# A change to a kernel

A Trainium2 kernel in Tile. Each change is traced through the code before it is run; then its result is given, and at the end why.

## The inputs

From the reference program:

~~~python
D_MODEL = 2048
BATCH = 1
SEQ = 256
DEPTH = 1
DEC_BATCH = 8
DEC_SEQ = 4
PAST_LEN = 2048
PAGE_SIZE = 128
N_HEADS = 8
HEAD_DIM = D_MODEL // 16
ATTN_WIDTH = N_HEADS * HEAD_DIM
MOBA_BLOCK = 256
MOBA_TOPK = 3
Q_BLOCK = 16
ROPE_THETA = 500000.0
ROPE_DIM = HEAD_DIM // 4
GMLP_GROUPS = 8
GMLP_CHUNK = 128
GMLP_WIDTH = D_MODEL // 2
GMLP_GROUP_DIM = GMLP_WIDTH // GMLP_GROUPS
IN_WIDTH = 3 * ATTN_WIDTH + 2 * GMLP_WIDTH
FFN_HIDDEN = -(-8 * D_MODEL // (3 * 256)) * 256
PLE_DIM = 256
NORM_EPS = 1e-6
NEG_INF = -1e30
kernel_name = "moba_gmlp_gated_hybrid_step"
_drawn_inputs = setup_inputs
def setup_inputs(seed: int = 0) -> dict:
    key = jax.random.key(seed)
    ks = jax.random.split(key, 32)
    f32 = jnp.float32
    n_pages = PAST_LEN // PAGE_SIZE
    n_used = DEC_BATCH * n_pages
    n_pool = n_used + max(1, n_used // 4)
    def nrm(k, shape, scale):
        return jax.random.normal(k, shape, f32) * scale
    def gain(k, shape):
        return 1.0 + 0.05 * jax.random.normal(k, shape, f32)
    page_table = jax.random.permutation(ks[0], n_pool)[:n_used].reshape(DEC_BATCH, n_pages).astype(jnp.int32)
    return {
        "x_prompt": nrm(ks[1], (BATCH, SEQ, D_MODEL), 1.0),
        "x_sample": nrm(ks[2], (DEC_BATCH, DEC_SEQ, D_MODEL), 1.0),
        "cache_k": nrm(ks[3], (DEPTH, n_pool, PAGE_SIZE, N_HEADS, HEAD_DIM), 1.0),
        "cache_v": nrm(ks[4], (DEPTH, n_pool, PAGE_SIZE, N_HEADS, HEAD_DIM), 1.0),
        "page_table": page_table,
        "p_prompt": nrm(ks[5], (DEPTH, BATCH, SEQ, PLE_DIM), 1.0),
        "p_sample": nrm(ks[6], (DEPTH, DEC_BATCH, DEC_SEQ, PLE_DIM), 1.0),
        "g_pre_mix": gain(ks[7], (DEPTH, D_MODEL)),
        "w_in": nrm(ks[8], (DEPTH, D_MODEL, IN_WIDTH), D_MODEL ** -0.5),
        "g_vnorm": gain(ks[9], (DEPTH, GMLP_WIDTH)),
        "w_spatial": nrm(ks[10], (DEPTH, GMLP_GROUPS, GMLP_CHUNK, GMLP_CHUNK), GMLP_CHUNK ** -0.5),
        "b_spatial": 1.0 + 0.1 * jax.random.normal(ks[11], (DEPTH, GMLP_GROUPS, GMLP_CHUNK), f32),
        "w_a_out": nrm(ks[12], (DEPTH, ATTN_WIDTH, D_MODEL), ATTN_WIDTH ** -0.5),
        "w_b_out": nrm(ks[13], (DEPTH, GMLP_WIDTH, D_MODEL), GMLP_WIDTH ** -0.5),
        "w_gate": nrm(ks[14], (DEPTH, D_MODEL, 2 * D_MODEL), D_MODEL ** -0.5),
        "w_o": nrm(ks[15], (DEPTH, D_MODEL, D_MODEL), D_MODEL ** -0.5),
        "g_post_mix": gain(ks[16], (DEPTH, D_MODEL)),
        "g_pre_ffn": gain(ks[17], (DEPTH, D_MODEL)),
        "w_ffn_in": nrm(ks[18], (DEPTH, D_MODEL, 2 * FFN_HIDDEN), D_MODEL ** -0.5),
        "w_ffn_out": nrm(ks[19], (DEPTH, FFN_HIDDEN, D_MODEL), FFN_HIDDEN ** -0.5),
        "g_post_ffn": gain(ks[20], (DEPTH, D_MODEL)),
        "g_ple": gain(ks[21], (DEPTH, D_MODEL)),
        "w_ple_gate": nrm(ks[22], (DEPTH, D_MODEL, D_MODEL), D_MODEL ** -0.5),
        "w_ple": nrm(ks[23], (DEPTH, PLE_DIM, D_MODEL), PLE_DIM ** -0.5),
    }
def setup_inputs(seed=0):
    import zlib
    import numpy as np
    out = dict(_drawn_inputs(seed))
    spreads = {}
    factors = {'g_ple': 22.71}
    for name, (base, spread) in spreads.items():
        noise = np.random.default_rng([zlib.crc32(name.encode()), seed]).standard_normal(out[name].shape)
        drawn = base * np.exp(spread * noise) if base else spread * noise
        out[name] = __import__('jax').numpy.asarray(drawn.astype(out[name].dtype))
    for name, factor in factors.items():
        out[name] = (out[name] * factor).astype(out[name].dtype)
    return out
~~~

## The kernel

This version passes the check below.

~~~python
from contextlib import ExitStack
import numpy as np
import concourse.bass as bass
import concourse.tile as tile
from concourse import mybir
from concourse._compat import with_exitstack
F32 = mybir.dt.float32
F32R = mybir.dt.float32r
I32 = mybir.dt.int32
AF = mybir.ActivationFunctionType
ALU = mybir.AluOpType
AX = mybir.AxisListType
PSUM = bass.MemoryType.PSUM
D = 2048
KD = D // 128
SEQ = 256
NB = 8
NS = 4
PAST = 2048
PAGE = 128
NPG = PAST // PAGE
H = 8
HD = 128
TOPK = 3
BLK = 256
NBLK = PAST // BLK
NPOOL = 160
FF = 5632
PLE = 256
EPS = 1e-6
NEG = -1e30
T = SEQ + NB * NS
TS = NB * NS
SCALE = HD ** -0.5
GC = 256
QUADS = NPG // 4
WR, BIG, MAIN = 4, 3, 490.0
C_ID, C_G, C_OWN, C_L = 0, 128, 256, 256 + TS * NB
C_PERM = C_L + NBLK * NBLK
C_CAUS, C_COS, C_SIN = 0, 128, 128 + T
C_MIX = C_SIN + T
C_TRI, C_BD, C_R = 0, 128, 128 + NB
C_GM = C_R + TS
def constants():
    i = np.arange(128)
    t = np.arange(TS)
    part, h2, q = i // 8 % 4, i // 4 % 2, i % 4
    head = h2 * 4 + i // 32
    perm = np.zeros((128, C_PERM), np.float32)
    perm[:, C_ID:C_ID + 128] = np.eye(128)
    perm[:, C_G:C_G + 128] = (head[:, None] == head[None, :]) & (q[:, None] == q[None, :])
    for b in range(NB):
        ok = (part[:, None] == 0) & (t[None, :] // NS == b) & (t[None, :] % NS <= q[:, None])
        perm[:, C_OWN + b * TS:C_OWN + (b + 1) * TS] = np.where(ok, 0.0, NEG)
    n = np.arange(NBLK)
    perm[:, C_L:C_L + NBLK * NBLK] = (n[None, :] < n[:, None]).reshape(-1)
    c = np.zeros((128, C_MIX), np.float32)
    c[:, C_CAUS:C_CAUS + 128] = np.where(i[None, :] <= i[:, None], 0.0, NEG)
    m = np.zeros((128, C_GM), np.float32)
    m[:, C_TRI:C_TRI + 128] = (i[:, None] <= i[None, :])
    m[:TS, C_BD:C_BD + NB] = t[:, None] // NS == np.arange(NB)[None, :]
    m[:NS, C_R:C_R + TS] = np.arange(NS)[:, None] == t[None, :] % NS
    half = HD // 8
    e = (np.float32(-2.0) * np.arange(half, dtype=np.float32) / np.float32(2 * half)).astype(np.float32)
    freqs = np.power(np.float32(500000.0), e).astype(np.float32)
    pos = np.concatenate([np.arange(SEQ), PAST + t % NS]).astype(np.float32)
    ang = (pos[None, :] * freqs[:, None]).astype(np.float32)
    c[:2 * half, C_COS:C_COS + T] = np.tile(np.cos(ang), (2, 1))
    c[:2 * half, C_SIN:C_SIN + T] = np.concatenate([-np.sin(ang), np.sin(ang)])
    return perm, c, m
def drain(gen):
    for _ in gen:
        pass
def weave(a, ta, b, tb):
    pa = pb = 0.0
    while a or b:
        if a and (not b or pa * tb <= pb * ta):
            c = next(a, None)
            if c is None:
                a = None
            else:
                pa += c
                yield c
        else:
            c = next(b, None)
            if c is None:
                b = None
            else:
                pb += c
@with_exitstack
def tile_hybrid_step(ctx: ExitStack, tc: tile.TileContext, a: dict, o: list):
    nc = tc.nc
    y_p, y_s, kp_o, vp_o, ks_o, vs_o, gv_o = o
    perm = ctx.enter_context(tc.tile_pool(name="perm", bufs=1, side="left"))
    def pool(name, side):
        st = ExitStack()
        return st.enter_context(tc.tile_pool(name=name, bufs=1, side=side, reuse_waits="tile")), st
    p_h, end_h = pool("p_h", "left")
    p_kv, end_kv = pool("p_kv", "left")
    p_x0, end_x0 = pool("p_x0", "right")
    acc = ctx.enter_context(tc.tile_pool(name="acc", bufs=4, space=PSUM))
    aux = ctx.enter_context(tc.tile_pool(name="aux", bufs=3, space=PSUM))
    long = ctx.enter_context(tc.tile_pool(name="long", bufs=1, space=PSUM))
    cst = perm.tile([128, 128], F32, name="cst")
    nc.sync.dma_start(cst, a["c_perm"][:, :128])
    ident = cst
    x_tok = [p_x0.tile([128, D], F32, name=f"x{j}") for j in range(3)]
    xp = a["x_prompt"].rearrange("b s d -> (b s) d")
    xs = a["x_sample"].rearrange("b s d -> (b s) d")
    srcs = [(xp[0:128], 128), (xp[128:256], 128), (xs, TS)]
    for (src, n), t in zip(srcs, x_tok):
        nc.sync.dma_start(t[:n], src)
    gl = p_x0.tile([88, 128], F32, name="gl")
    for i, name in enumerate(["g_pre_mix", "g_post_mix", "g_pre_ffn", "g_post_ffn", "g_ple"]):
        nc.scalar.dma_start(gl[16 * i:16 * i + 16], a[name].rearrange("l (k p) -> (l k) p", p=128))
    nc.scalar.dma_start(gl[80:88], a["g_vnorm"].rearrange("l (k p) -> (l k) p", p=128))
    pt_sb = p_kv.tile([1, NB * NPG], I32, name="pt_sb")
    nc.scalar.dma_start(pt_sb, a["page_table"].rearrange("b n -> (b n)")[None, :])
    kcst = p_kv.tile([128, C_PERM - 128], F32, name="kcst")
    nc.scalar.dma_start(kcst, a["c_perm"][:, 128:])
    ones_d = perm.tile([128, 128], F32, name="ones_d")
    nc.vector.memset(ones_d, 1.0 / D)
    def bank(shape, name, pool=None, tag=None):
        return (pool or aux).tile(shape, F32, name=name, tag=tag or (pool or aux).name)
    gains = perm.tile([128, 88], F32, name="gains")
    gp = bank([128, 88], "gp")
    nc.tensor.transpose(gp, gl, ident[:88, :88])
    nc.vector.tensor_copy(gains, gp)
    g_pre, g_pm, g_pf, g_pof, g_pl, g_vn = (gains[:, 16 * i:min(16 * i + 16, 88)] for i in range(6))
    def rstd_of(dst, ms):
        nc.vector.tensor_scalar(dst, ms, EPS, None, op0=ALU.add)
        nc.vector.reciprocal(dst, dst)
        nc.scalar.activation(dst, dst, AF.Sqrt)
    hh = p_h.tile([128, KD, T], F32R, name="hh")
    hl = p_h.tile([128, KD, T], F32R, name="hl")
    for j, ((_, n), t) in enumerate(zip(srcs, x_tok)):
        st = p_x0.tile([128, 3], F32, name="st", bufs=3)
        for c in range(2):
            junk = perm.tile([128, 1024], F32, name="junk", tag="wl", bufs=3)
            nc.scalar.activation(junk[:n], t[:n, c * 1024:c * 1024 + 1024], AF.Square, accum_out=st[:n, c:c + 1])
        nc.vector.tensor_tensor(st[:n, 2:3], st[:n, 0:1], st[:n, 1:2], ALU.add)
        nc.vector.tensor_scalar(st[:n, 2:3], st[:n, 2:3], 1.0 / D, None, op0=ALU.mult)
        rstd_of(st[:n, 2:3], st[:n, 2:3])
        nc.vector.tensor_scalar(t[:n], t[:n], st[:n, 2:3], None, op0=ALU.mult)
    for k in range(KD):
        pt = bank([128, T], "pt")
        for j, ((_, n), t) in enumerate(zip(srcs, x_tok)):
            nc.tensor.transpose(pt[:, j * 128:j * 128 + n], t[:n, k * 128:k * 128 + 128], ident[:n, :n])
        nc.scalar.activation(hh[:, k], pt, AF.Copy, scale=g_pre[:, k:k + 1])
        nc.vector.scalar_tensor_tensor(hl[:, k], pt, g_pre[:, k:k + 1], hh[:, k], op0=ALU.mult, op1=ALU.subtract)
    end_x0.close()
    p_a, end_a = pool("p_a", "right")
    cm = p_a.tile([128, C_MIX], F32, name="cm")
    nc.scalar.dma_start(cm, a["c_mix"])
    def product(w, c0, ks, part, done, name):
        accs = [bank([128, T], f"{name}{t}", acc) for t in range(2)]
        n = len(ks)
        for k0 in range(0, n, 4):
            m = min(4, n - k0)
            raw = perm.tile([128, 4, GC], F32, name="wr", bufs=WR)
            r0 = ks[k0] * 128
            nc.sync.dma_start(raw[:, :m], w[r0:r0 + m * 128, c0:c0 + GC].rearrange("(k p) c -> p k c", p=128))
            wh = perm.tile([128, 4, GC], F32R, name="wh", bufs=3)
            wl = perm.tile([128, 4, GC], F32R, name="wl", tag="wl", bufs=3)
            nc.scalar.copy(wh[:, :m], raw[:, :m])
            nc.vector.tensor_tensor(wl[:, :m], raw[:, :m], wh[:, :m], ALU.subtract)
            for i in range(m):
                k = k0 + i
                xh, xl = part(k)
                for t in range(2):
                    c = slice(t * 128, t * 128 + 128)
                    nc.tensor.matmul(accs[t], wh[:, i, c], xh, start=k == 0, stop=False)
                    nc.tensor.matmul(accs[t], wh[:, i, c], xl, start=False, stop=False)
                    nc.tensor.matmul(accs[t], wl[:, i, c], xh, start=False, stop=k == n - 1)
            yield 0.74 * m
        done(accs)
        yield 0.0
    K16, K8 = list(range(16)), list(range(8))
    def hpart(k):
        return hh[:, k], hl[:, k]
    w_in = a["w_in"].rearrange("l k c -> (l k) c")
    w_gate = a["w_gate"].rearrange("l k c -> (l k) c")
    A = p_h.tile([128, H, T], F32, name="A")
    qT = A
    kT = p_a.tile([128, H, T], F32, name="kT")
    v_tok = p_a.tile([128, 2, H * HD], F32, name="v_tok")
    vo = p_kv.tile([TS, H * HD], F32, name="vo")
    cos = cm[:32, C_COS:C_COS + T][:, None, :].to_broadcast([32, 2, T])
    sin = cm[:32, C_SIN:C_SIN + T][:, None, :].to_broadcast([32, 2, T])
    swap = [(i + 16) % 32 for i in range(32)]
    def rope(dst, accs, h):
        for t in range(2):
            nc.scalar.copy(dst[:, h + t], accs[t])
        r = p_a.tile([32, 2, T], F32, name="rope", bufs=1)
        nc.vector.stream_shuffle(r, dst[:32, h:h + 2], swap)
        nc.vector.tensor_tensor(r, r, sin, ALU.mult)
        nc.vector.tensor_tensor(dst[:32, h:h + 2], dst[:32, h:h + 2], cos, ALU.mult)
        nc.vector.tensor_tensor(dst[:32, h:h + 2], dst[:32, h:h + 2], r, ALU.add)
    def to_tokens(src, dst, dst_s):
        pt = bank([128, 3, 128], "tt")
        for j in range(3):
            n = 128 if j < 2 else TS
            nc.tensor.transpose(pt[:n, j], src[:, j * 128:j * 128 + n], ident)
        nc.scalar.copy(dst, pt[:, 0:2])
        nc.vector.tensor_copy(dst_s, pt[:TS, 2])
    def rows(out_p):
        return out_p.rearrange("l b (j p) h d -> p (l b j) (h d)", p=128)
    def q_gen():
        for g in range(4):
            yield from product(w_in, g * GC, K16, hpart, lambda x, g=g: rope(qT, x, 2 * g), "q")
    qs = p_kv.tile([128, H, TS], F32, name="qs")
    ko = p_kv.tile([128, H, TS], F32, name="ko")
    def k_gen():
        def done(x, h):
            rope(kT, x, h)
            c = p_a.tile([128, 2, GC], F32, name="k_tok", bufs=2)
            cs = p_a.tile([TS, GC], F32, name="ks_tok", bufs=2)
            for t in range(2):
                to_tokens(kT[:, h + t], c[:, :, t * 128:t * 128 + 128], cs[:, t * 128:t * 128 + 128])
            nc.gpsimd.dma_start(rows(kp_o)[:, :, h * HD:h * HD + GC], c)
            nc.gpsimd.dma_start(ks_o.rearrange("l b s h d -> (l b s) (h d)")[:, h * HD:h * HD + GC], cs)
        for g in range(4):
            yield from product(w_in, H * HD + g * GC, K16, hpart, lambda x, g=g: done(x, 2 * g), "k")
        nc.gpsimd.tensor_copy(ko, kT[:, :, SEQ:])
    def v_gen():
        def done(x, h):
            for t in range(2):
                vT = p_a.tile([128, T], F32, name="vT", bufs=2)
                nc.scalar.copy(vT, x[t])
                c = slice((h + t) * HD, (h + t) * HD + HD)
                to_tokens(vT, v_tok[:, :, c], vo[:, c])
        for g in range(4):
            yield from product(w_in, 2 * H * HD + g * GC, K16, hpart, lambda x, g=g: done(x, 2 * g), "v")
        nc.gpsimd.dma_start(rows(vp_o), v_tok)
        nc.gpsimd.dma_start(vs_o.rearrange("l b s h d -> (l b s) (h d)"), vo)
    caus = cm[:, C_CAUS:C_CAUS + 128]
    def softmax2(s, n):
        st = p_a.tile([128, 4], F32, name="sm2", bufs=2)
        nc.vector.tensor_reduce(st[:, 0:2], s, axis=AX.X, op=ALU.max)
        nc.vector.tensor_tensor(s, s, st[:, 0:2][:, :, None].to_broadcast([128, 2, n]), ALU.subtract)
        nc.scalar.activation(s, s, AF.Exp)
        nc.vector.tensor_reduce(st[:, 2:4], s, axis=AX.X, op=ALU.add)
        nc.vector.reciprocal(st[:, 2:4], st[:, 2:4])
        nc.vector.tensor_tensor(s, s, st[:, 2:4][:, :, None].to_broadcast([128, 2, n]), ALU.mult)
    def prompt_gen():
        for h in range(0, H, 2):
            p0 = p_a.tile([128, 2, 128], F32, name="p0", bufs=1)
            p1 = p_a.tile([128, 2, 256], F32, name="p1", bufs=1)
            cb = caus[:, None, :].to_broadcast([128, 2, 128])
            s0 = bank([128, 2, 128], "s0")
            s1 = bank([128, 2, 256], "s1")
            for t in range(2):
                nc.tensor.matmul(s0[:, t], qT[:, h + t, 0:128], kT[:, h + t, 0:128], start=True, stop=True)
            for t in range(2):
                nc.tensor.matmul(s1[:, t], qT[:, h + t, 128:256], kT[:, h + t, 0:256], start=True, stop=True)
            nc.vector.scalar_tensor_tensor(p0, s0, SCALE, cb, op0=ALU.mult, op1=ALU.add)
            nc.scalar.activation(p1[:, :, 0:128], s1[:, :, 0:128], AF.Copy, scale=SCALE)
            nc.vector.scalar_tensor_tensor(p1[:, :, 128:256], s1[:, :, 128:256], SCALE, cb, op0=ALU.mult, op1=ALU.add)
            softmax2(p0, 128)
            softmax2(p1, 256)
            yield 2.8
            for t in range(2):
                tp = bank([128, 3, 128], "tp")
                nc.tensor.transpose(tp[:, 0], p0[:, t], ident)
                nc.tensor.transpose(tp[:, 1], p1[:, t, 0:128], ident)
                nc.tensor.transpose(tp[:, 2], p1[:, t, 128:256], ident)
                pT = p_a.tile([128, 3, 128], F32, name="pT", bufs=1)
                nc.vector.tensor_copy(pT, tp)
                ov = bank([128, 256], "ov")
                v0 = v_tok[:, 0, (h + t) * 128:(h + t + 1) * 128]
                v1 = v_tok[:, 1, (h + t) * 128:(h + t + 1) * 128]
                nc.tensor.matmul(ov[:, 0:128], v0, pT[:, 0], start=True, stop=True)
                nc.tensor.matmul(ov[:, 128:256], v0, pT[:, 1], start=True, stop=False)
                nc.tensor.matmul(ov[:, 128:256], v1, pT[:, 2], start=False, stop=True)
                nc.scalar.copy(A[:, h + t, 0:SEQ], ov)
            yield 2.0
    w_b = a["w_b_out"].rearrange("l k c -> (l k) c")
    late = {}
    def gmlp_gen():
        p_bb, late["end_bb"] = pool("p_bb", "right")
        p_g, end_g = pool("p_g", "right")
        late["p_bb"] = p_bb
        gm = p_g.tile([128, C_GM], F32, name="gm")
        nc.sync.dma_start(gm, a["c_gm"])
        wsp = p_g.tile([128, H, 128], F32, name="wsp", tag="vn")
        nc.sync.dma_start(wsp, a["w_spatial"].rearrange("l g t s -> t (l g) s"))
        brow = p_g.tile([H, 128], F32, name="brow")
        nc.sync.dma_start(brow, a["b_spatial"].rearrange("l g t -> (l g) t"))
        wst = p_g.tile([128, H, 128], F32, name="wst")
        tri = gm[:, C_TRI:C_TRI + 128][:, None, :].to_broadcast([128, 4, 128])
        for g in range(0, H, 4):
            tp = bank([128, 4, 128], "wt")
            for t in range(4):
                nc.tensor.transpose(tp[:, t], wsp[:, g + t], ident)
            nc.vector.tensor_tensor(wst[:, g:g + 4], tp, tri, ALU.mult)
        w4 = p_g.tile([NS, H, NS], F32, name="w4")
        nc.vector.tensor_copy(w4, wst[:NS, :, :NS])
        rp = bank([TS, H, NS], "rp")
        nc.tensor.matmul(rp, gm[:NS, C_R:C_R + TS], w4, start=True, stop=True)
        wr = p_g.tile([TS, H, NS], F32, name="w4r")
        nc.vector.tensor_copy(wr, rp)
        bd = p_g.tile([TS, H, NB, NS], F32, name="bd")
        for g in range(H):
            nc.vector.tensor_tensor(bd[:, g], wr[:, g][:, None, :].to_broadcast([TS, NB, NS]),
                                    gm[:TS, C_BD:C_BD + NB][:, :, None].to_broadcast([TS, NB, NS]), ALU.mult)
        bs = p_g.tile([H, NB, NS], F32, name="bs")
        nc.vector.tensor_copy(bs, brow[:, :NS][:, None, :].to_broadcast([H, NB, NS]))
        yield 2.0
        vg = p_bb.tile([128, H, T], F32, name="vg", tag="bb")
        st = p_g.tile([128, T], F32, name="lnst")
        s2 = p_g.tile([128, T], F32, name="lns2")
        def done_vg(x, h):
            for t in range(2):
                nc.scalar.activation(vg[:, h + t], x[t], AF.Gelu_apprx_tanh)
        for g in range(4):
            yield from product(w_in, 3 * H * HD + H * 128 + g * GC, K16, hpart, lambda x, g=g: done_vg(x, 2 * g), "g")
        def mean(src):
            ps = bank([128, T], "lnp")
            nc.tensor.matmul(ps, ones_d, src, start=True, stop=True)
            return ps
        nc.vector.tensor_reduce(st, vg.rearrange("p g t -> p t g"), axis=AX.X, op=ALU.add)
        m = mean(st)
        nc.scalar.mul(st, m, float(D // (H * 128)))
        nc.vector.tensor_tensor(vg, vg, st[:, None, :].to_broadcast([128, H, T]), ALU.subtract)
        for g in range(H):
            sq = p_g.tile([128, T], F32, name="lnsq", bufs=2)
            nc.scalar.activation(s2 if g == 0 else sq, vg[:, g], AF.Square)
            if g:
                nc.vector.tensor_tensor(s2, s2, sq, ALU.add)
        m = mean(s2)
        nc.scalar.mul(s2, m, float(D // (H * 128)))
        rstd_of(s2, s2)
        yield 2.0
        vn = p_g.tile([128, 2, H * 128], F32, name="vn", tag="vn")
        vns = p_g.tile([TS, H * 128], F32, name="vns")
        for g in range(H):
            nc.vector.scalar_tensor_tensor(vg[:, g], vg[:, g], g_vn[:, g:g + 1], s2, op0=ALU.mult, op1=ALU.mult)
            c = slice(g * 128, g * 128 + 128)
            to_tokens(vg[:, g], vn[:, :, c], vns[:, c])
            if g % 2:
                yield 0.8
        nc.gpsimd.dma_start(gv_o.rearrange("l b s c -> (l b s) c"), vns)
        bb = p_bb.tile([128, 2, H, T], F32R, name="bhl", tag="bb")
        late["bb"] = bb
        def sel(g):
            return ident[:H, g:g + 1].to_broadcast([H, 128])
        def done_u(x, h):
            for t in range(2):
                g = h + t
                u = p_g.tile([128, T], F32, name="u", bufs=2)
                nc.scalar.activation(u, x[t], AF.Gelu_apprx_tanh)
                sp = bank([128, T], "sp")
                for c in range(2):
                    cs = slice(c * 128, c * 128 + 128)
                    nc.tensor.matmul(sp[:, cs], vn[:, c, g * 128:g * 128 + 128], wst[:, g], start=True, stop=False)
                    nc.tensor.matmul(sp[:, cs], sel(g), brow, start=False, stop=True)
                nc.tensor.matmul(sp[:, SEQ:], vns[:, g * 128:g * 128 + 128], bd[:, g].rearrange("p b s -> p (b s)"),
                                 start=True, stop=False)
                nc.tensor.matmul(sp[:, SEQ:], sel(g), bs.rearrange("p b s -> p (b s)"), start=False, stop=True)
                nc.vector.tensor_tensor(u, u, sp, ALU.mult)
                nc.scalar.copy(bb[:, 0, g], u)
                nc.vector.tensor_tensor(bb[:, 1, g], u, bb[:, 0, g], ALU.subtract)
        for g in range(4):
            yield from product(w_in, 3 * H * HD + g * GC, K16, hpart, lambda x, g=g: done_u(x, 2 * g), "u")
        end_g.close()
    def gate_gen():
        p_t, late["end_t"] = pool("p_t", "right")
        late["p_t"] = p_t
        tb = p_t.tile([128, KD, T], F32, name="tb")
        bb = late["bb"]
        def done_b(x, g):
            for t in range(2):
                nc.scalar.copy(tb[:, 2 * g + t], x[t])
        def done_g(x, g):
            for t in range(2):
                m = 2 * g + t
                sg = p_t.tile([128, T], F32, name="sg", bufs=4)
                nc.scalar.activation(sg, x[t], AF.Sigmoid)
                nc.vector.tensor_tensor(tb[:, m], tb[:, m], sg, ALU.mult)
        def done_a(x, g):
            for t in range(2):
                nc.scalar.activation(ta[:, 2 * g + t], x[t], AF.Sigmoid)
        for g in range(8):
            yield from product(w_b, g * GC, K8, lambda k: (bb[:, 0, k], bb[:, 1, k]), lambda x, g=g: done_b(x, g), "b")
        ta = late["p_bb"].tile([128, KD, T], F32, name="ta", tag="bb")
        late["ta"], late["tb"] = ta, tb
        for g in range(8):
            yield from product(w_gate, D + g * GC, K16, hpart, lambda x, g=g: done_g(x, g), "gb")
        for g in range(8):
            yield from product(w_gate, g * GC, K16, hpart, lambda x, g=g: done_a(x, g), "ga")
    def main_gen():
        yield from v_gen()
        yield from prompt_gen()
        end_a.close()
        yield from gmlp_gen()
        yield from gate_gen()
    ck = a["cache_k"].rearrange("l n p h d -> (l n) p (h d)")
    cv = a["cache_v"].rearrange("l n p h d -> (l n) p (h d)")
    same = kcst[:, C_G - 128:C_G]
    own = kcst[:, C_OWN - 128:C_OWN - 128 + NB * TS].rearrange("p (b t) -> p b t", t=TS)
    before = kcst[:, C_L - 128:C_L - 128 + NBLK * NBLK].rearrange("p (n m) -> p n m", m=NBLK)
    inv = p_kv.tile([128, NB], F32, name="inv")
    qr = p_kv.tile([128, 4, H, TS], F32, name="qr")
    qb = [p_kv.tile([128, 32, 32], F32, name=f"qb{i}") for i in range(2)]
    qo = [p_kv.tile([128, H, 32], F32, name=f"qo{i}") for i in range(2)]
    mx = [p_kv.tile([128, 32], F32, name=f"mx{i}") for i in range(2)]
    P = [None] * NB
    issued = []
    def page_loads(src, b, t, dsts):
        with ExitStack() as st:
            if len(issued) >= 4:
                st.enter_context(tc.issue_after(issued[-4].ins))
            r = nc.sync.value_load(pt_sb[0:1, b * NPG + t:b * NPG + t + 1], min_val=0, max_val=NPOOL - 1)
        pg = src[bass.ds(r, 1)]
        for dst, view in dsts:
            d = nc.sync.dma_start(dst, view(pg))
        issued.append(d)
    def q_parts():
        for t in qb + qo + mx:
            nc.gpsimd.memset(t, 0.0)
        spread = p_kv.tile([128, 4, 4, 32], F32, name="spread", tag="page", bufs=3)
        nc.vector.tensor_copy(spread, ident.rearrange("p (d i) -> p d i", i=32)[:, :, None, :].to_broadcast([128, 4, 4, 32]))
        for half in range(2):
            ps = bank([128, 2, H, TS], "qrp")
            for i in range(2):
                dq = 2 * half + i
                nc.tensor.matmul(ps[:, i], spread[:, dq].rearrange("p a i -> p (a i)"),
                                 qs, start=True, stop=True)
            nc.scalar.copy(qr[:, 2 * half:2 * half + 2], ps)
    def pages(s):
        return s[:, :PAST // 4].rearrange("p (n j t) -> p n t j", t=4, j=32)
    def scores(b):
        Q = qb[b % 2].rearrange("p (h d g) c -> p h d g c", h=2, d=4)
        for part in range(4):
            r = slice(32 * part, 32 * part + 32)
            for h2 in range(2):
                c = 8 * part + 4 * h2
                nc.gpsimd.tensor_copy(Q[r, h2, :, :, c:c + 4], qr[r, :, 4 * h2:4 * h2 + 4, b * NS:b * NS + NS])
        sp = bank([128, NPG, 32], "scores", long)
        for quad in range(QUADS):
            kt = [p_kv.tile([128, 4, 512], F32, name="kt", tag="big", bufs=BIG) for _ in range(2)]
            for t in range(4):
                raw = p_kv.tile([128, H * HD], F32, name="page", bufs=3)
                page_loads(ck, b, 4 * quad + t, [(raw, lambda pg: pg.rearrange("o p c -> (o p) c"))])
                for h2 in range(2):
                    nc.vector.transpose(kt[h2][:, t], raw[:, 512 * h2:512 * h2 + 512])
                if t < 3:
                    yield 1.0
            for h2 in range(2):
                for dq in range(4):
                    for g in range(4):
                        nc.tensor.matmul(sp[32 * g:32 * g + 32, 4 * quad:4 * quad + 4], Q[:, h2, dq, g],
                                         kt[h2][:, :, 128 * g + 32 * dq:128 * g + 32 * dq + 32],
                                         start=h2 == 0 and dq == 0, stop=h2 == 1 and dq == 3)
            yield 1.0
        P[b] = p_kv.tile([128, PAST // 4 + TS], F32, name=f"P{b}")
        nc.scalar.activation(pages(P[b]), sp.rearrange("p (n t) j -> p n t j", t=4), AF.Copy, scale=SCALE)
    def softmax(b):
        s = P[b]
        w = qo[b % 2].rearrange("p (h g) c -> p h g c", h=2)
        q4 = qs[:, :, b * NS:b * NS + NS].rearrange("p (h g) q -> p h g q", h=2)
        for h2 in range(2):
            nc.gpsimd.tensor_copy(w[:, h2, :, 4 * h2:4 * h2 + 4], q4[:, h2])
        op = bank([128, TS], "own")
        for h2 in range(2):
            for g in range(4):
                nc.tensor.matmul(op[32 * g:32 * g + 32], w[:, h2, g], ko[:, 4 * h2 + g], start=h2 == 0, stop=h2 == 1)
        so = s[:, PAST // 4:]
        nc.vector.scalar_tensor_tensor(so, op, SCALE, own[:, b], op0=ALU.mult, op1=ALU.add)
        gp = p_kv.tile([128, QUADS, 4], F32, name="gpage", bufs=2)
        nc.vector.tensor_reduce(gp, pages(s), axis=AX.X, op=ALU.add)
        g = p_kv.tile([128, NBLK], F32, name="gate", bufs=2)
        nc.vector.tensor_reduce(g, gp.rearrange("p n (u v) -> p (n u) v", v=2), axis=AX.X, op=ALU.add)
        gs = bank([128, NBLK], "gsum")
        nc.tensor.matmul(gs, same, g, start=True, stop=True)
        nc.vector.tensor_copy(g, gs)
        gn = g[:, :, None].to_broadcast([128, NBLK, NBLK])
        gm = g[:, None, :].to_broadcast([128, NBLK, NBLK])
        gt = p_kv.tile([128, NBLK, NBLK], F32, name="gt")
        ge = p_kv.tile([128, NBLK, NBLK], F32, name="ge")
        nc.vector.tensor_tensor(gt, gm, gn, ALU.is_gt)
        nc.vector.tensor_tensor(ge, gm, gn, ALU.is_equal)
        nc.vector.tensor_tensor(ge, ge, before, ALU.mult)
        nc.vector.tensor_tensor(gt, gt, ge, ALU.add)
        pen = p_kv.tile([128, NBLK], F32, name="pen", bufs=2)
        nc.vector.tensor_reduce(pen, gt, axis=AX.X, op=ALU.add)
        nc.vector.tensor_scalar(gp.rearrange("p n (u v) -> p (n u) v", v=2), pen[:, :, None].to_broadcast([128, NBLK, 2]),
                                float(TOPK) - 0.5, NEG, op0=ALU.is_gt, op1=ALU.mult)
        nc.vector.tensor_tensor(pages(s), pages(s), gp[:, :, :, None].to_broadcast([128, QUADS, 4, 32]), ALU.add)
        m = mx[b % 2]
        nc.vector.tensor_reduce(m[:, 0:1], s, axis=AX.X, op=ALU.max)
        mt = p_kv.tile([128, 32], F32, name="mt", bufs=2)
        nc.vector.transpose(mt, m)
        mr = p_kv.tile([128, 8], F32, name="mr", bufs=2)
        nc.vector.tensor_reduce(mr, mt.rearrange("p (a k) -> p k a", k=8), axis=AX.X, op=ALU.max)
        nc.vector.tensor_scalar(mt.rearrange("p (a k) -> p a k", k=8), mr[:, None, :].to_broadcast([128, 4, 8]),
                                -1.0, None, op0=ALU.mult)
        nm = p_kv.tile([128, 32], F32, name="nm", bufs=2)
        nc.vector.transpose(nm, mt)
        rs = p_kv.tile([128, 1], F32, name="rs", bufs=2)
        nc.scalar.activation(s, s, AF.Exp, bias=nm[:, 0:1], accum_out=rs)
        rp = bank([128, 1], "rsum")
        nc.tensor.matmul(rp, same, rs, start=True, stop=True)
        nc.vector.reciprocal(inv[:, b:b + 1], rp)
    def weights_T(b):
        t = p_kv.tile([128, 1024], F32, name="pt", tag="page", bufs=3)
        pp = bank([128, QUADS, 128], "ptp")
        for quad in range(QUADS):
            nc.tensor.transpose(pp[:, quad], P[b][:, quad * 128:quad * 128 + 128], ident)
        po = bank([TS, 128], "pop")
        nc.tensor.matmul(po, P[b][:, PAST // 4:], ident, start=True, stop=True)
        nc.scalar.copy(t[:, 0:512], pp.rearrange("p n r -> p (n r)"))
        nc.scalar.copy(t[:TS, 512:640], po)
        nc.gpsimd.memset(t[:, 640:896], 0.0)
        return t
    def values(b, t):
        pT = t[:, 0:512].rearrange("p (n r) -> p n r", r=128)
        oa = bank([128, 2, HD], "values", long)
        vv = vo.rearrange("p (h g d) -> p h g d", h=2, d=HD)
        for g in range(4):
            nc.tensor.matmul(oa[32 * g:32 * g + 8], t[:TS, 512 + 32 * g:512 + 32 * g + 8], vv[:, :, g],
                             start=True, stop=False)
        for quad in range(QUADS):
            vt = [p_kv.tile([128, 2, H * HD], F32, name="vt", tag="big", bufs=BIG) for _ in range(2)]
            for i in range(4):
                page_loads(cv, b, 4 * quad + i, [
                    (vt[half][i::4], lambda pg, half=half: pg[:, half * 64:half * 64 + 64].rearrange(
                        "o (a j) c -> j (o a) c", j=32)) for half in range(2)])
                if i < 3:
                    yield 1.0
            for part in range(4):
                v = vt[part // 2][:, part % 2].rearrange("p (h g d) -> p h g d", h=2, d=HD)
                for g in range(4):
                    nc.tensor.matmul(oa[32 * g:32 * g + 8], pT[:, quad, 32 * g + 8 * part:32 * g + 8 * part + 8],
                                     v[:, :, g], start=False, stop=quad == QUADS - 1 and part == 3)
            yield 1.0
        ob = t[:, 640:896].rearrange("p (h d) -> p h d", h=2)
        for g in range(4):
            r = slice(32 * g, 32 * g + 8)
            if g % 2:
                nc.scalar.activation(ob[r], oa[r], AF.Copy, scale=inv[r, b:b + 1])
            else:
                nc.vector.tensor_scalar(ob[r], oa[r], inv[r, b:b + 1], None, op0=ALU.mult)
        at = bank([128, H, NS], "at")
        for h2 in range(2):
            pick = ident.rearrange("p (g r) -> p g r", r=32)[:, :, 4 * h2:4 * h2 + 4]
            nc.tensor.matmul(at[:, 4 * h2:4 * h2 + 4], ob[:, h2], pick, start=True, stop=True)
        nc.vector.tensor_copy(A[:, :, SEQ + b * NS:SEQ + b * NS + NS], at)
    def cache_gen():
        for b in range(NB):
            yield from scores(b)
            if b:
                softmax(b - 1)
        softmax(NB - 1)
        t = weights_T(0)
        for b in range(NB):
            nxt = weights_T(b + 1) if b < NB - 1 else None
            yield from values(b, t)
            t = nxt
    drain(q_gen())
    nc.gpsimd.tensor_copy(qs, qT[:, :, SEQ:])
    drain(k_gen())
    q_parts()
    drain(weave(main_gen(), MAIN, cache_gen(), 256.0))
    end_kv.close()
    ta, tb = late["ta"], late["tb"]
    p_ab, end_ab = pool("p_ab", "right")
    ah = p_ab.tile([128, H, T], F32R, name="ah")
    al = p_ab.tile([128, H, T], F32R, name="al")
    nc.scalar.copy(ah, A)
    nc.vector.tensor_tensor(al, A, ah, ALU.subtract)
    end_h.close()
    p_x, _x = pool("p_x", "left")
    x1 = p_x.tile([128, KD, T], F32, name="x1")
    p_m, end_m = pool("p_m", "left")
    mh = p_m.tile([128, KD, T], F32R, name="mh")
    ml = p_m.tile([128, KD, T], F32R, name="ml")
    mo_f = p_m.tile([128, KD, T], F32, name="mo_f")
    w_a = a["w_a_out"].rearrange("l k c -> (l k) c")
    def mix_gen():
        for g in range(8):
            def done(x):
                for t in range(2):
                    m = 2 * g + t
                    nc.vector.tensor_tensor(ta[:, m], ta[:, m], x[t], ALU.mult)
                    nc.vector.tensor_tensor(ta[:, m], ta[:, m], tb[:, m], ALU.add)
                    nc.scalar.copy(mh[:, m], ta[:, m])
                    nc.vector.tensor_tensor(ml[:, m], ta[:, m], mh[:, m], ALU.subtract)
            yield from product(w_a, g * GC, K8, lambda k: (ah[:, k], al[:, k]), done, "a")
    drain(mix_gen())
    end_ab.close()
    late["end_t"].close()
    late["end_bb"].close()
    p_xt, end_xt = pool("p_xt", "left")
    for c in range(4):
        xc = [p_xt.tile([128, 512], F32, name=f"xc{j}", bufs=2) for j in range(3)]
        for (src, n), t in zip(srcs, xc):
            nc.sync.dma_start(t[:n], src[:, c * 512:c * 512 + 512])
        for k in range(4):
            pt = bank([128, T], "pt")
            for j, ((_, n), t) in enumerate(zip(srcs, xc)):
                nc.tensor.transpose(pt[:, j * 128:j * 128 + n], t[:n, k * 128:k * 128 + 128], ident[:n, :n])
            nc.vector.tensor_copy(x1[:, 4 * c + k], pt)
    w_o = a["w_o"].rearrange("l k c -> (l k) c")
    p_n, end_n = pool("p_n", "right")
    ssq = {}
    def add_square(key, src):
        if key not in ssq:
            ssq[key] = p_n.tile([128, T], F32, name=f"ssq_{key}", tag="ssq", bufs=2)
            nc.scalar.activation(ssq[key], src, AF.Square)
        else:
            q = p_n.tile([128, T], F32, name="sq", bufs=3)
            nc.scalar.activation(q, src, AF.Square)
            nc.gpsimd.tensor_tensor(ssq[key], ssq[key], q, ALU.add)
    def norm_of(key):
        ps = bank([128, T], "nrm")
        nc.tensor.matmul(ps, ones_d, ssq[key], start=True, stop=True)
        r = p_n.tile([128, T], F32, name=f"r_{key}", tag="rstd", bufs=3)
        rstd_of(r, ps)
        return r
    def wo_done(x, g):
        for t in range(2):
            nc.scalar.copy(mo_f[:, 2 * g + t], x[t])
            add_square("mo", mo_f[:, 2 * g + t])
    for g in range(8):
        drain(product(w_o, g * GC, K16, lambda k: (mh[:, k], ml[:, k]), lambda x, g=g: wo_done(x, g), "o"))
    p_z, end_z = pool("p_z", "right")
    zh = p_z.tile([128, KD, T], F32R, name="zh")
    zl = p_z.tile([128, KD, T], F32R, name="zl")
    def residual(src, rstd, g_post, g_next, key):
        for m in range(KD):
            nc.vector.scalar_tensor_tensor(src[:, m], src[:, m], g_post[:, m:m + 1], rstd, op0=ALU.mult, op1=ALU.mult)
            nc.vector.tensor_tensor(x1[:, m], x1[:, m], src[:, m], ALU.add)
            nc.scalar.activation(zh[:, m], x1[:, m], AF.Copy, scale=g_next[:, m:m + 1])
            nc.vector.scalar_tensor_tensor(zl[:, m], x1[:, m], g_next[:, m:m + 1], zh[:, m],
                                           op0=ALU.mult, op1=ALU.subtract)
            add_square(key, x1[:, m])
    residual(mo_f, norm_of("mo"), g_pm, g_pf, "x1")
    end_xt.close()
    end_m.close()
    r2 = norm_of("x1")
    w_fi = a["w_ffn_in"].rearrange("l k c -> (l k) c")
    w_fo = a["w_ffn_out"].rearrange("l k c -> (l k) c")
    HT = FF // 128 // 2
    p_f, end_f = pool("p_f", "left")
    dh = p_f.tile([128, HT, T], F32R, name="dh", tag="dh")
    dl = p_f.tile([128, HT, T], F32R, name="dl")
    fo = p_f.tile([128, KD, T], F32, name="fo")
    def zpart(k):
        return zh[:, k], zl[:, k]
    for half in range(2):
        for g in range(HT // 2):
            c0 = half * HT * 128 + g * GC
            sg = [p_f.tile([128, T], F32, name="fs", bufs=4) for _ in range(2)]
            def done_a(x):
                for t in range(2):
                    nc.vector.tensor_tensor(sg[t], x[t], r2, ALU.mult)
                    nc.scalar.activation(sg[t], sg[t], AF.Silu)
                    nc.vector.tensor_tensor(sg[t], sg[t], r2, ALU.mult)
            def done_g(x):
                for t in range(2):
                    m = 2 * g + t
                    nc.vector.tensor_tensor(sg[t], sg[t], x[t], ALU.mult)
                    nc.scalar.copy(dh[:, m], sg[t])
                    nc.vector.tensor_tensor(dl[:, m], sg[t], dh[:, m], ALU.subtract)
            drain(product(w_fi, c0, K16, zpart, done_a, "fa"))
            drain(product(w_fi, FF + c0, K16, zpart, done_g, "fg"))
        def fo_done(x, g):
            for t in range(2):
                m = 2 * g + t
                if half == 0:
                    nc.scalar.copy(fo[:, m], x[t])
                else:
                    nc.vector.tensor_tensor(fo[:, m], fo[:, m], x[t], ALU.add)
                    add_square("fo", fo[:, m])
        ks = list(range(half * HT, half * HT + HT))
        for g in range(8):
            drain(product(w_fo, g * GC, ks, lambda k: (dh[:, k], dl[:, k]), lambda x, g=g: fo_done(x, g), "f"))
    pp_ = a["p_prompt"].rearrange("l b s c -> (l b s) c")
    ps_ = a["p_sample"].rearrange("l b s c -> (l b s) c")
    psrc = [(pp_[0:128], 128), (pp_[128:256], 128), (ps_, TS)]
    p_tok = [p_n.tile([128, PLE], F32, name=f"ptok{j}") for j in range(3)]
    for (src, n), t in zip(psrc, p_tok):
        nc.sync.dma_start(t[:n], src)
    ph = p_n.tile([128, 2, T], F32R, name="ph")
    pl = p_n.tile([128, 2, T], F32R, name="pl")
    for k in range(2):
        pt = bank([128, T], "pt")
        for j, ((_, n), t) in enumerate(zip(psrc, p_tok)):
            nc.tensor.transpose(pt[:, j * 128:j * 128 + n], t[:n, k * 128:k * 128 + 128], ident[:n, :n])
        nc.scalar.copy(ph[:, k], pt)
        nc.vector.tensor_tensor(pl[:, k], pt, ph[:, k], ALU.subtract)
    w_ple = a["w_ple"].rearrange("l k c -> (l k) c")
    w_pg = a["w_ple_gate"].rearrange("l k c -> (l k) c")
    le = p_f.tile([128, KD, T], F32, name="le", tag="dh")
    def le_done(x, g):
        for t in range(2):
            nc.scalar.copy(le[:, 2 * g + t], x[t])
    for g in range(8):
        drain(product(w_ple, g * GC, [0, 1], lambda k: (ph[:, k], pl[:, k]), lambda x, g=g: le_done(x, g), "le"))
    residual(fo, norm_of("fo"), g_pof, g_pl, "x2")
    r3 = norm_of("x2")
    outs = [y_p.rearrange("b s d -> (b s) d")[0:128], y_p.rearrange("b s d -> (b s) d")[128:256],
            y_s.rearrange("b s d -> (b s) d")]
    def pg_done(x, g):
        for t in range(2):
            m = 2 * g + t
            gt = p_f.tile([128, T], F32, name="pgt", tag="fs", bufs=4)
            nc.vector.tensor_tensor(gt, x[t], r3, ALU.mult)
            nc.scalar.activation(gt, gt, AF.Sigmoid)
            nc.vector.tensor_tensor(gt, gt, le[:, m], ALU.mult)
            nc.vector.tensor_tensor(x1[:, m], x1[:, m], gt, ALU.add)
        if g % 2 == 0:
            return
        for j in range(3):
            n = 128 if j < 2 else TS
            pt = bank([128, 512], "yt")
            for i in range(4):
                nc.tensor.transpose(pt[:n, i * 128:i * 128 + 128], x1[:, 2 * g - 2 + i, j * 128:j * 128 + n], ident)
            yt = p_n.tile([128, 512], F32, name="yt", bufs=3)
            nc.scalar.copy(yt[:n], pt[:n])
            nc.sync.dma_start(outs[j][:, (g // 2) * 512:(g // 2) * 512 + 512], yt[:n])
    for g in range(8):
        drain(product(w_pg, g * GC, K16, zpart, lambda x, g=g: pg_done(x, g), "pg"))
    for end in (end_f, _x, end_z, end_n):
        end.close()
_INS = ["x_prompt", "x_sample", "cache_k", "cache_v", "page_table", "p_prompt", "p_sample", "g_pre_mix", "w_in",
        "g_vnorm", "w_spatial", "b_spatial", "w_a_out", "w_b_out", "w_gate", "w_o", "g_post_mix", "g_pre_ffn",
        "w_ffn_in", "w_ffn_out", "g_post_ffn", "g_ple", "w_ple_gate", "w_ple"]
_OUTS = [(1, SEQ, D), (NB, NS, D), (1, 1, SEQ, H, HD), (1, 1, SEQ, H, HD), (1, NB, NS, H, HD), (1, NB, NS, H, HD),
         (1, NB, NS, H * 128)]
def kernel(**inputs):
    import concourse.bacc as _bacc
    from concourse.bass_utils import run_bass_kernel_spmd as _run
    nc = _bacc.Bacc("TRN2", target_bir_lowering=False, num_devices=1)
    c_perm, c_mix, c_gm = constants()
    given = {n: np.ascontiguousarray(inputs[n]) for n in _INS} | {"c_perm": c_perm, "c_mix": c_mix, "c_gm": c_gm}
    arrays, args = {}, {}
    for name, v in given.items():
        arrays[f"in_{name}"] = v
        args[name] = nc.dram_tensor(f"in_{name}", v.shape, mybir.dt.from_np(v.dtype), kind="ExternalInput").ap()
    outs = [nc.dram_tensor(f"out_{i}", s, F32, kind="ExternalOutput").ap() for i, s in enumerate(_OUTS)]
    with tile.TileContext(nc) as tc:
        tile_hybrid_step(tc, args, outs)
    r = _run(nc, [arrays], core_ids=[0])
    return tuple(r.results[0][f"out_{i}"] for i in range(len(_OUTS)))
~~~

## The check

Each version is built for the chip and then run in the instruction-level simulator with its race detector on. The run must end, and the outputs must be finite and agree with the reference within bounds. A version can fail by a data race, a semaphore race, a deadlock, NaN or inf, wrong values, a read of memory that it has not written, or a refusal by the build. The simulator fills memory that was never written with NaN and refuses most reads of bytes that still belong to an earlier tile. Tile gives a tile its slot at its first write; tiles of one tag take their slots in the order in which the code first writes them, while other ready work may be reordered; a deadlock over slots is found when the kernel is built.

## Change 1, to the kernel above

~~~diff
--- before.py
+++ after.py
@@ -34,7 +34,7 @@
 SCALE = HD ** -0.5
 GC = 256
 QUADS = NPG // 4
-WR, BIG, MAIN = 4, 3, 490.0
+WR, BIG, PG, PT, AUX, MAIN = 4, 4, 3, 1, 2, 440.0
 C_ID, C_G, C_OWN, C_L = 0, 128, 256, 256 + TS * NB
 C_PERM = C_L + NBLK * NBLK
 C_CAUS, C_COS, C_SIN = 0, 128, 128 + T
@@ -98,9 +98,9 @@
     p_h, end_h = pool("p_h", "left")
     p_kv, end_kv = pool("p_kv", "left")
     p_x0, end_x0 = pool("p_x0", "right")
-    acc = ctx.enter_context(tc.tile_pool(name="acc", bufs=4, space=PSUM))
-    aux = ctx.enter_context(tc.tile_pool(name="aux", bufs=3, space=PSUM))
-    long = ctx.enter_context(tc.tile_pool(name="long", bufs=1, space=PSUM))
+    acc = ctx.enter_context(tc.tile_pool(name="acc", bufs=6 - AUX, space=PSUM))
+    aux = ctx.enter_context(tc.tile_pool(name="aux", bufs=AUX, space=PSUM))
+    long = ctx.enter_context(tc.tile_pool(name="long", bufs=2, space=PSUM))
     cst = perm.tile([128, 128], F32, name="cst")
     nc.sync.dma_start(cst, a["c_perm"][:, :128])
     ident = cst
@@ -389,7 +389,6 @@
         for g in range(8):
             yield from product(w_gate, g * GC, K16, hpart, lambda x, g=g: done_a(x, g), "ga")
     def main_gen():
-        yield from v_gen()
         yield from prompt_gen()
         end_a.close()
         yield from gmlp_gen()
@@ -418,7 +417,7 @@
     def q_parts():
         for t in qb + qo + mx:
             nc.gpsimd.memset(t, 0.0)
-        spread = p_kv.tile([128, 4, 4, 32], F32, name="spread", tag="page", bufs=3)
+        spread = p_kv.tile([128, 4, 4, 32], F32, name="spread", tag="page", bufs=PG)
         nc.vector.tensor_copy(spread, ident.rearrange("p (d i) -> p d i", i=32)[:, :, None, :].to_broadcast([128, 4, 4, 32]))
         for half in range(2):
             ps = bank([128, 2, H, TS], "qrp")
@@ -440,7 +439,7 @@
         for quad in range(QUADS):
             kt = [p_kv.tile([128, 4, 512], F32, name="kt", tag="big", bufs=BIG) for _ in range(2)]
             for t in range(4):
-                raw = p_kv.tile([128, H * HD], F32, name="page", bufs=3)
+                raw = p_kv.tile([128, H * HD], F32, name="page", bufs=PG)
                 page_loads(ck, b, 4 * quad + t, [(raw, lambda pg: pg.rearrange("o p c -> (o p) c"))])
                 for h2 in range(2):
                     nc.vector.transpose(kt[h2][:, t], raw[:, 512 * h2:512 * h2 + 512])
@@ -453,7 +452,7 @@
                                          kt[h2][:, :, 128 * g + 32 * dq:128 * g + 32 * dq + 32],
                                          start=h2 == 0 and dq == 0, stop=h2 == 1 and dq == 3)
             yield 1.0
-        P[b] = p_kv.tile([128, PAST // 4 + TS], F32, name=f"P{b}")
+        P[b] = p_kv.tile([128, PAST // 4 + TS], F32, name=f"P{b}", tag="P", bufs=3)
         nc.scalar.activation(pages(P[b]), sp.rearrange("p (n t) j -> p n t j", t=4), AF.Copy, scale=SCALE)
     def softmax(b):
         s = P[b]
@@ -503,7 +502,7 @@
         nc.tensor.matmul(rp, same, rs, start=True, stop=True)
         nc.vector.reciprocal(inv[:, b:b + 1], rp)
     def weights_T(b):
-        t = p_kv.tile([128, 1024], F32, name="pt", tag="page", bufs=3)
+        t = p_kv.tile([128, 896], F32, name="pt", bufs=PT)
         pp = bank([128, QUADS, 128], "ptp")
         for quad in range(QUADS):
             nc.tensor.transpose(pp[:, quad], P[b][:, quad * 128:quad * 128 + 128], ident)
@@ -546,22 +545,33 @@
             pick = ident.rearrange("p (g r) -> p g r", r=32)[:, :, 4 * h2:4 * h2 + 4]
             nc.tensor.matmul(at[:, 4 * h2:4 * h2 + 4], ob[:, h2], pick, start=True, stop=True)
         nc.vector.tensor_copy(A[:, :, SEQ + b * NS:SEQ + b * NS + NS], at)
+    def by_fours(gens):
+        while gens:
+            for g in list(gens):
+                for _ in range(4):
+                    if next(g, None) is None:
+                        gens.remove(g)
+                        break
+                    yield 1.0
+    def first_gen():
+        for b in range(2):
+            yield from scores(b)
+            softmax(b)
     def cache_gen():
         for b in range(NB):
-            yield from scores(b)
-            if b:
-                softmax(b - 1)
-        softmax(NB - 1)
-        t = weights_T(0)
-        for b in range(NB):
-            nxt = weights_T(b + 1) if b < NB - 1 else None
-            yield from values(b, t)
-            t = nxt
+            t = weights_T(b)
+            gens = [values(b, t)]
+            if b + 2 < NB:
+                gens.append(scores(b + 2))
+            yield from by_fours(gens)
+            if b + 2 < NB:
+                softmax(b + 2)
     drain(q_gen())
     nc.gpsimd.tensor_copy(qs, qT[:, :, SEQ:])
     drain(k_gen())
     q_parts()
-    drain(weave(main_gen(), MAIN, cache_gen(), 256.0))
+    drain(weave(v_gen(), 47.0, first_gen(), 32.0))
+    drain(weave(main_gen(), MAIN, cache_gen(), 224.0))
     end_kv.close()
     ta, tb = late["ta"], late["tb"]
     p_ab, end_ab = pool("p_ab", "right")
~~~

### Trace

1. The hunks, in order.
- Constants: `BIG` 3 to 4; new `PG`=3, `PT`=1, `AUX`=2; `MAIN` 440.
- PSUM pools: `acc` stays at 6-2=4, `aux` goes from 3 to 2, `long` from 1 to 2.
- `main_gen` no longer starts with `v_gen()`.
- `spread` and `page` keep 3 slots under a new name.
- `P{b}` becomes tag "P" with 3 slots instead of eight tiles.
- `weights_T` leaves tag "page": width 896, own tag "pt", one slot.
- New `by_fours` and `first_gen`; `cache_gen` interleaves `values(b)` with `scores(b + 2)`; there are two weaves instead of one.

2. PSUM count. 4+2+2 = 8 banks of 2 KiB, as 4+3+1 was. The largest tiles are `[128, NPG, 32]` = 512 fp32 and `ptp` = 512 fp32, each exactly one bank. The Trainium skill gives 8 banks per partition, so the pools fit.

3. SBUF space. In `p_kv`, bytes per partition:
- pt_sb 512, kcst 448*4 = 1792, vo 4096, qs and ko 2048, inv 32, qr 4096, qb 8192, qo 2048, mx 256: 23072.
- big 4*8192 = 32768, page 12288, P 3*2176 = 6528, pt 3584: 55168.
- gpage 128, gate 64, gt and ge 512, pen 64, mt 256, mr 64, nm 256, rs 64 (32-byte padding): 1408.
- Sum 79648. The previous total was 78752, so growth is 896.

`perm`: 512+512+352+16384+12288+12288 = 42336. `p_h`: 18432*2+9216 = 46080. Left side: 168064.

Right side while `p_kv` is open:
- `p_a` is 2816+9216+8192+2304+4096+2048+2304+64+1024+2048+1536 = 35648.
- `p_bb` 18432 plus `p_g` (672+8192+512+4096+128+128+1024+128+1152+1152+2304+4096+2304 = 25888) is 44320.
- `p_bb` plus `p_t` (18432+4608) is 41472.

Peak 168064+44320 = 212384. The Trainium skill's SBUF page puts usable space at about 208 KiB, leaving a few hundred bytes. It fits, though narrowly; any further small reservation by the builder is not printed.

4. `by_fours` by hand. `values` yields after i=0,1,2 and again after the quad's matmuls: four per quad, 16 in all. `scores` yields after t=0,1,2 and after its matmuls: also four per quad, 16 in all. Trip 1 runs quad 0 of values, then quad 0 of scores; trip 4 runs quad 3 of each. In trip 5 `next` runs the tail (normalise, `at`, write to `A`), returns None, and the generator is removed; scores then writes `P[b+2]` and is removed. The loop walks `list(gens)`, so removal skips nothing. For b=6 and 7 only values is present. Every quad and tail runs once.

5. Could tag "big" deadlock with two users? In code order `vt` of a quad is fully consumed by `v[:, :, g]` matmuls before its fourth yield, and only then are the two `kt` written. At most two of four slots are live at any first write. Releases always point backwards in code order, so no cycle forms.

6. Tag "long". First trips: sp(0) and sp(1) occupy two slots and are emptied into P0 and P1. Then oa(0), sp(2); both tails precede oa(1), sp(3); finally oa(6), oa(7). Never more than two live. Does sp's `start=` clear oa's partial sums? `first_mm` clears one bank across written quadrants, and two live tiles sit in different banks. Inside oa, each g owns quadrant 32g and starts once. Inside sp, a quad's group ends before the next `start`. No sum is disturbed.

7. Tag "aux" with two slots. Places with two live: `s0`/`s1` in `prompt_gen`, both read before `yield 2.8`; `pp`/`po` in `weights_T`, both copied out with no yield between. `tp` is read into `pT` before `ov` is written. `op`, `gs`, `rp`, `at`, `sp` in `done_u`, `lnp`, `nrm` and `yt` are each read before the next is written. Nothing in aux lives across a yield, so weaving cannot put a third in between. `pp(b+1)` held while the single "pt" slot waits? That slot frees after `at(b)`, whose first write is earlier in the same tag's order. Hence it is released.

8. Tag "P" with three slots. `P[2]` comes in trip b=0, `P[3]` in trip 1 after P[0]'s last read in `weights_T(0)`; in the middle, `P[5]` in trip 3 follows `weights_T(2)`; `P[7]` in trip 5 follows `weights_T(4)`. Live tiles are P[b+1] and P[b+2] plus at most the one just read. Softmax(b) precedes `weights_T(b)` for each b: 0 and 1 in `first_gen`, the rest at the end of trip b-2.

9. `pt` at 896 columns: 0:512, `t[:TS, 512:640]`, and `t[:, 640:896]` memset. Does values read anything uncovered? `t[:TS, 512 + 32 * g:...]` reads 32 written rows; `ob[:, h2]` reads all 128 rows, zeroed by memset except the eight rows per quadrant written. All covered. `t(b+1)` is written after `at(b)`'s matmuls, tracked by Tile.

10. Shared state by parity: `qb[b % 2]` is rewritten by scores(b+2), with scores(b) already finished; the same diagonal blocks are overwritten, the rest stays zero. After the memset in `q_parts`, `qo` and `mx` likewise are used only inside `softmax`. `inv[:, b:b + 1]` is written before `values(b)`.

11. Moved reads. `softmax` in `first_gen` reads `ko` and `qs`, written in `k_gen` and the copy after `q_gen`, both earlier. `values` reads `vo`, completed by the first weave. `prompt_gen` reads `v_tok`, also complete, and `end_a.close()` still follows `prompt_gen`. `A` aliases `qT`; values writes columns from SEQ onward, whose old content was already copied to `qs`; prompt reads columns below 256.

12. Weave arithmetic: v_gen advances 4*16*0.74 = 47.36 and first_gen 32; the second weave is passed `MAIN` 440 against 128+96 = 224. When one side ends the other is run out, so both weaves complete. `issue_after(issued[-4].ins)` points to an earlier load on SP, so it adds no cycle.

13. Weighing. No operand, engine or layout changed; slot counts close in every tag. The riskiest new access is scores(b+2) accumulating beside values(b) in tag "long", closed by `bufs=2`, which gives separate banks. The remaining doubt is the few hundred spare bytes of SBUF, where an unseen reservation would give a build refusal. The forecast is a pass.

Verdict before the run: it passes the check (chance of passing: 88 in 100).

### Result

The version passed the check.

## Why change 1 passed

A near version deadlocked:

~~~text
DeadlockException: Deadlock detected!
Tile pt_4081 (needed by I-4091, InstMemset from kernel.py::513) is waiting for a slot of tag 'pt' (without tag= or offset=, a tile's tag is its name) of pool 'p_kv' (bufs=1); all of that tag's slots are held by pt_2739.
Tile scores_2894 (needed by I-2996, InstMatmult from kernel.py::451) is waiting for a slot of tag 'long' of pool 'long' (bufs=1); all of that tag's slots are held by values_2750.
Tile vt_3391 (needed by I-3402, InstDMACopy from kernel.py::415) is waiting for a slot of tag 'big' of pool 'p_kv' (bufs=4); all of that tag's slots are held by kt_2895, kt_2896, kt_3215, kt_3216.
[cut]
~~~

From that version to this one:

~~~diff
--- before.py
+++ after.py
@@ -35,5 +35,5 @@
 GC = 256
 QUADS = NPG // 4
-WR, BIG, PG, PT, MAIN = 4, 4, 3, 1, 440.0
+WR, BIG, PG, PT, AUX, MAIN = 4, 4, 3, 1, 2, 440.0
 C_ID, C_G, C_OWN, C_L = 0, 128, 256, 256 + TS * NB
 C_PERM = C_L + NBLK * NBLK
@@ -99,7 +99,7 @@
     p_kv, end_kv = pool("p_kv", "left")
     p_x0, end_x0 = pool("p_x0", "right")
-    acc = ctx.enter_context(tc.tile_pool(name="acc", bufs=4, space=PSUM))
-    aux = ctx.enter_context(tc.tile_pool(name="aux", bufs=3, space=PSUM))
-    long = ctx.enter_context(tc.tile_pool(name="long", bufs=1, space=PSUM))
+    acc = ctx.enter_context(tc.tile_pool(name="acc", bufs=6 - AUX, space=PSUM))
+    aux = ctx.enter_context(tc.tile_pool(name="aux", bufs=AUX, space=PSUM))
+    long = ctx.enter_context(tc.tile_pool(name="long", bufs=2, space=PSUM))
     cst = perm.tile([128, 128], F32, name="cst")
     nc.sync.dma_start(cst, a["c_perm"][:, :128])
~~~

The place most likely to break is tag "long". After the change `by_fours` runs a quad of `values(b)` and then a quad of `scores(b + 2)`, so `oa` is still accumulating (its group ends only at `quad == QUADS - 1 and part == 3`) when `sp` gets its first matmul. Two tiles of the tag must be live together, and `long = ctx.enter_context(tc.tile_pool(name="long", bufs=2, space=PSUM))` gives them two slots; `AUX`=2 pays for the extra bank, 4+2+2 = 8.

The near version kept `bufs=1`. Its message shows the cycle: `scores_2894` waits for the slot held by `values_2750`; without scores matmuls the `kt` tiles are never released, and `kt_2895, kt_2896, kt_3215, kt_3216` hold all four "big" slots; `vt_3391` therefore waits, so `values` likely cannot finish and free its "long" slot. `pt_4081` waits behind `pt_2739`, likely the tile those values still read.

With two slots, `sp` starts at once, `kt` is released each quad, and the cycle is gone. The rule, that a tile waits until a slot of its tag is released, comes from the message.

On a chip. No chip run of this version is shown, and a pass in the simulator leaves that open.

The trace in hindsight. The forecast was right. Step 6 decided it: never more than two live tiles in "long", with `bufs=2`. Step 5 reached a true outcome on an incomplete ground: "Releases always point backwards in code order, so no cycle forms". The near version has the same code order and four "big" slots, yet deadlocked, because the matmuls that free `kt` wait for a "long" slot; step 5 needs step 6. Step 7 holds: in code order no tile of "aux" lives across a yield, and only `s0`/`s1` and `pp`/`po` are live two at a time, so the count of two stands. No number was found wrong in steps 2, 4 and 8. The result settles step 3's doubt about the few hundred spare bytes: the build accepted the space.

To carry over. When two generators sharing a one-slot PSUM tag are interleaved, count the tiles of that tag live at once, and follow a wait there into the SBUF tags whose release depends on the stalled matmuls.
